# Placement of the routing scratch tensors in SBUF for the two MoE layers

A Trainium2 kernel in raw Bass, reviewed for correctness before it was run.

## The reference

~~~python
import jax, jax.numpy as jnp
from jax import lax
import numpy as np
D_MODEL = 1024
BATCH = 1
SEQ = 512
DEPTH = 2
N_MIXERS = 2
N_CONV_LAYERS = (DEPTH + 1) // 2
N_SGU_LAYERS = DEPTH // 2
CONV_WIDTH = 3
SGU_WIDTH = 2 * D_MODEL
SGU_HEADS = 8
SGU_HEAD_DIM = SGU_WIDTH // SGU_HEADS
CHUNK = 128
N_EXPERTS = 16
N_GROUPS = 4
EXPERTS_PER_GROUP = N_EXPERTS // N_GROUPS
TOP_K = 2
EXPERT_FF = D_MODEL // 2
DEEPNORM_ALPHA = (2 * DEPTH) ** 0.25
DEEPNORM_BETA = (8 * DEPTH) ** -0.25
LN_EPS = 1e-5
kernel_name = 'hybrid_conv_sgu_grouped_moe_deepnorm'
def layer_norm(x, g, b):
    xf = x.astype(jnp.float32)
    mu = jnp.mean(xf, axis=-1, keepdims=True)
    var = jnp.mean(jnp.square(xf - mu), axis=-1, keepdims=True)
    y = (xf - mu) * lax.rsqrt(var + LN_EPS)
    return (y * g.astype(jnp.float32) + b.astype(jnp.float32)).astype(x.dtype)
def short_conv_mixer(x, w_in, conv_w, w_out):
    d = x.shape[-1]
    bch = jnp.einsum('bsd,de->bse', x, w_in)
    b_gate, c_gate, h = jnp.split(bch, 3, axis=-1)
    z = lax.conv_general_dilated(
        c_gate * h, conv_w[:, None, :], window_strides=(1,),
        padding=[(CONV_WIDTH - 1, 0)],
        dimension_numbers=('NWC', 'WIO', 'NWC'), feature_group_count=d)
    return jnp.einsum('bsd,de->bse', b_gate * z, w_out)
def chunked_sgu_mixer(x, w_in, ln_g, ln_b, w_s, b_s, w_out):
    bn, s, _ = x.shape
    uv = jax.nn.gelu(jnp.einsum('bsd,de->bse', x, w_in), approximate=False)
    u, v = jnp.split(uv, 2, axis=-1)
    v = layer_norm(v, ln_g, ln_b)
    v = v.reshape(bn, s // CHUNK, CHUNK, SGU_HEADS, SGU_HEAD_DIM)
    causal = jnp.tril(jnp.ones((CHUNK, CHUNK), dtype=bool))
    w_causal = jnp.where(causal[None], w_s, 0)
    mixed = jnp.einsum('hij,bnjhc->bnihc', w_causal, v) + b_s.T[:, :, None]
    mixed = mixed.reshape(bn, s, SGU_WIDTH)
    return jnp.einsum('bsf,fd->bsd', u * mixed, w_out)
def grouped_moe(x, router_w, router_bias, w_gate, w_up, w_down):
    bn, s, d = x.shape
    xt = x.reshape(bn * s, d)
    logits = jnp.einsum('td,de->te', xt.astype(jnp.float32), router_w.astype(jnp.float32))
    scores = jax.nn.sigmoid(logits)
    biased = (scores + router_bias.astype(jnp.float32)).reshape(-1, N_GROUPS, EXPERTS_PER_GROUP)
    group_score = lax.top_k(biased, TOP_K)[0].sum(-1)
    group = jnp.argmax(group_score, axis=-1)
    in_group = jnp.take_along_axis(biased, group[:, None, None], axis=1)[:, 0]
    _, local_idx = lax.top_k(in_group, TOP_K)
    expert_idx = group[:, None] * EXPERTS_PER_GROUP + local_idx
    w = jnp.take_along_axis(scores, expert_idx, axis=1)
    w = w / jnp.sum(w, axis=-1, keepdims=True)
    gates = jnp.einsum('tk,tke->te', w, jax.nn.one_hot(expert_idx, N_EXPERTS, dtype=jnp.float32)).astype(x.dtype)
    y = jnp.zeros_like(xt)
    for e in range(N_EXPERTS):
        h = jax.nn.silu(xt @ w_gate[e]) * (xt @ w_up[e])
        y = y + gates[:, e:e + 1] * (h @ w_down[e])
    return y.reshape(bn, s, d)
def setup_inputs(seed: int = 0) -> dict:
    key = jax.random.key(seed)
    ks = jax.random.split(key, 20)
    f32 = jnp.float32
    D, E, F = D_MODEL, N_EXPERTS, EXPERT_FF
    nrm = lambda k, shape, scale: jax.random.normal(k, shape, f32) * scale
    return {
        'x': nrm(ks[0], (BATCH, SEQ, D), 1.0),
        'a_w_in': nrm(ks[1], (N_CONV_LAYERS, D, 3 * D), D ** -0.5),
        'a_conv_w': nrm(ks[2], (N_CONV_LAYERS, CONV_WIDTH, D), CONV_WIDTH ** -0.5),
        'a_w_out': nrm(ks[3], (N_CONV_LAYERS, D, D), D ** -0.5 * DEEPNORM_BETA),
        'b_w_in': nrm(ks[4], (N_SGU_LAYERS, D, 2 * SGU_WIDTH), D ** -0.5),
        'b_ln_g': 1.0 + nrm(ks[5], (N_SGU_LAYERS, SGU_WIDTH), 0.02),
        'b_ln_b': nrm(ks[6], (N_SGU_LAYERS, SGU_WIDTH), 0.02),
        'b_ws': nrm(ks[7], (N_SGU_LAYERS, SGU_HEADS, CHUNK, CHUNK), CHUNK ** -0.5),
        'b_bs': 1.0 + nrm(ks[8], (N_SGU_LAYERS, SGU_HEADS, CHUNK), 0.1),
        'b_w_out': nrm(ks[9], (N_SGU_LAYERS, SGU_WIDTH, D), SGU_WIDTH ** -0.5 * DEEPNORM_BETA),
        'router_w': nrm(ks[10], (D, E), D ** -0.5),
        'router_bias': nrm(ks[11], (E,), 0.01),
        'moe_w_gate': nrm(ks[12], (DEPTH, E, D, F), D ** -0.5),
        'moe_w_up': nrm(ks[13], (DEPTH, E, D, F), D ** -0.5),
        'moe_w_down': nrm(ks[14], (DEPTH, E, F, D), F ** -0.5 * DEEPNORM_BETA),
        'ln_mix_g': 1.0 + nrm(ks[15], (DEPTH, D), 0.02),
        'ln_mix_b': nrm(ks[16], (DEPTH, D), 0.02),
        'ln_ffn_g': 1.0 + nrm(ks[17], (DEPTH, D), 0.02),
        'ln_ffn_b': nrm(ks[18], (DEPTH, D), 0.02),
    }
def reference(x, a_w_in, a_conv_w, a_w_out, b_w_in, b_ln_g, b_ln_b, b_ws, b_bs, b_w_out,
              router_w, router_bias, moe_w_gate, moe_w_up, moe_w_down,
              ln_mix_g, ln_mix_b, ln_ffn_g, ln_ffn_b):
    for i in range(DEPTH):
        j = i // N_MIXERS
        if i % N_MIXERS == 0:
            m = short_conv_mixer(x, a_w_in[j], a_conv_w[j], a_w_out[j])
        else:
            m = chunked_sgu_mixer(x, b_w_in[j], b_ln_g[j], b_ln_b[j], b_ws[j], b_bs[j], b_w_out[j])
        x = layer_norm(DEEPNORM_ALPHA * x + m, ln_mix_g[i], ln_mix_b[i])
        f = grouped_moe(x, router_w, router_bias, moe_w_gate[i], moe_w_up[i], moe_w_down[i])
        x = layer_norm(DEEPNORM_ALPHA * x + f, ln_ffn_g[i], ln_ffn_b[i])
    return x
_drawn_inputs = setup_inputs
def setup_inputs(seed=0):
    import zlib
    import numpy as np
    out = dict(_drawn_inputs(seed))
    spreads = {}
    factors = {'b_ln_g': 3.956, 'b_ln_b': 5.588}
    for name, (base, spread) in spreads.items():
        noise = np.random.default_rng([zlib.crc32(name.encode()), seed]).standard_normal(out[name].shape)
        drawn = base * np.exp(spread * noise) if base else spread * noise
        out[name] = __import__('jax').numpy.asarray(drawn.astype(out[name].dtype))
    for name, factor in factors.items():
        out[name] = (out[name] * factor).astype(out[name].dtype)
    return out
~~~

## The kernel before

This version failed with a data race:

~~~text
RaceCondition: Single-core race (core 0)
WRITE(gates0_136) without proper synchronization with prior op WRITE(ffn_par_69) that updates par_in to 48, but this WRITE only waited on par_in >= 32. The prior op is SDMA packets on HWDGE queue of Activation (qActDynamicHW) engines 0,1,2,3,4,5,6,7,8,9,10,11,12,13,14,15 (#17 on engine 0).
Prior Instruction I-2239 : ACT DMACopy out=[dt.float32@ffn_par_69_set:[[2048, 128], [1, 1024]]] in=[dt.float32@in_ln_par_set+2048:[[0, 128], [1, 1024]]] queue=qActDynamicHW mode=Copy oob_is_err=True cce_op=AluOpType.bypass single_packet=False ant_dge_precooked=True  update:S[par_in]+=16
Current Instruction I-4200 : DVE TensorTensor out=[dt.float32@gates0_136_set:[[64, 128], [1, 64]]] in=[dt.float32@score_113_set:[[64, 128], [1, 64]], dt.bfloat16@sel_118_set:[[64, 128], [1, 64]]] op=AluOpType.mult  update:S[dve_step]++1
~~~

Parts that the change does not touch are left out, as marked.

~~~python
import concourse.bass as bass
from concourse import mybir
from contextlib import ExitStack
F32 = mybir.dt.float32
F32R = mybir.dt.float32r
BF16 = mybir.dt.bfloat16
I32 = mybir.dt.int32
ALU = mybir.AluOpType
ACT = mybir.ActivationFunctionType
AX = mybir.AxisListType
P = 128
D = 1024
S = 512
NT = S // P
KD = D // P
BANK = 512
E = 16
T = 112
TILES = -(-S // T)
G = 4
F = 512
KF = F // P
SGU = 2048
NC = SGU // P
H = 8
ALPHA = 4.0 ** 0.25
EPS = 1e-5
KB = 1024
UN = 1024
RING = 8
N_CONV = 3 * KD
CRING = 6
OUT0 = N_CONV
GU, DN = KD, KF
EU = GU + DN
MOE = [OUT0 + KD, 0]
U0 = MOE[0] + E * EU
V0 = U0 + NC
SO0 = V0 + 16
MOE[1] = SO0 + 16
UNITS = MOE[1] + E * EU
def gu0(layer, e):
    return MOE[layer] + (0 if e == 0 else GU + EU * (e - 1))
def dn0(layer, e):
    return MOE[layer] + (GU + EU * e + GU if e < E - 1 else GU + EU * e)
def slot_of(n):
    return n % CRING if n < N_CONV else (n + CRING - N_CONV % RING) % RING
def before(n):
    back = CRING if n < N_CONV else RING
    m = n - back
    return m if m >= 0 and slot_of(m) == slot_of(n) else None
def pool_owned():
    own = [False] * UNITS
    for layer in (0, 1):
        for k in (1, 3, 5, 7):
            own[gu0(layer, 0) + k] = True
        for e in range(1, E):
            own[gu0(layer, e) + 3] = True
        for e in range(E):
            own[dn0(layer, e) + 3] = True
    return own
POOL = pool_owned()
LO_DVE = [sum(not x for x in POOL[:n + 1]) for n in range(UNITS)]
LO_POOL = [sum(POOL[:n + 1]) for n in range(UNITS)]
INDEX = list(range(UNITS))
def pair_count():
    seen, out = [0] * (RING // 2), []
    for n in range(0, UNITS, 2):
        seen[slot_of(n) // 2] += 1
        out += [seen[slot_of(n) // 2]] * 2
    return out
PAIRS = pair_count()
def at(count, n, step, i):
    if isinstance(i, int):
        return count[n + step * i]
    return i * (count[n + step] - count[n]) + count[n]
class Chain:
    def __init__(self, eng, sem):
        self.eng, self.sem, self.n, self.i, self.per = eng, sem, 0, 0, 0
    def post(self, ins):
        ins.then_inc(self.sem, 1)
        self.n += 1
    def sync(self):
        self.eng.wait_ge(self.sem, self.n if isinstance(self.i, int) else self.i * self.per + self.n)
    def step(self, ins):
        self.post(ins)
        self.sync()
    def enter(self, i, per):
        self.i, self.per, self.start = i, per, self.n
    def leave(self, turns):
        assert self.n - self.start == self.per, (self.n - self.start, self.per)
        self.i, self.n = 0, self.start + self.per * turns
def plus(c, i, k=2):
    return k * i + c if isinstance(i, int) else i * k + c
def is_zero(n):
    return isinstance(n, int) and n == 0
def hybrid_decoder(nc, x, x_t, w_dense0, w_moe, w_dense1, conv_w, router_w, router_bias,
                   w_s, b_s, v_gain, v_bias, ln_par, out):
    ctx = ExitStack()
    with ctx:
        base = -(-nc.sbuf_base // 64) * 64
        top = [base]
        def place(name, shape, dt, offset=None):
            size = 2 if dt == BF16 else 4
            for d in shape[1:]:
                size *= d
            if offset is None:
                offset = top[0]
                top[0] += -(-size // 32) * 32
                assert top[0] <= nc.sbuf_usable_end, (name, top[0], nc.sbuf_usable_end)
            else:
                offset += zone
            return nc.alloc_sbuf_tensor_at(name, shape, dt, offset=offset)
        raw = place("raw", [P, RING, UN], F32)
        hi = place("hi", [P, RING, UN], F32R)
        lo = place("lo", [P, RING, UN], F32R)
        zone = top[0]
        top[0] += 96 * KB
        X = place("X", [P, NT, D], F32, 80 * KB)
        xT_hi = place("xT_hi", [P, KD, S], F32R, 0)
        xT_lo = place("xT_lo", [P, KD, S], F32R, 16 * KB)
        xT_raw = place("xT_raw", [P, KD, S], F32, 32 * KB)
        bz_hi = place("bz_hi", [P, KD, S], F32R, 32 * KB)
        bz_lo = place("bz_lo", [P, KD, S], F32R, 48 * KB)
        cgate = place("cgate", [P, S], F32, 64 * KB)
        ch = place("ch", [P, 2 + S], F32, 66 * KB)
        z = place("z", [P, S], F32, 69 * KB)
        U = place("U", [P, NC, S], F32, 32 * KB)
        V = place("V", [P, NC, NT, P], F32, 64 * KB)
        g2_hi = place("g2_hi", [P, NC // 2, S], F32R, 32 * KB)
        g2_lo = place("g2_lo", [P, NC // 2, S], F32R, 64 * KB)
        xTt = [place(f"xTt{l}", [P, KD, P], F32, o) for l, o in ((0, 8 * KB), (1, 56 * KB))]
        mix_par = [place(f"mix_par{l}", [P, 2, D], F32, o) for l, o in ((0, 72 * KB), (1, 48 * KB))]
        ffn_par = place("ffn_par", [P, 2, D], F32, 72 * KB)
        xg = place("xg", [P, 2, D], F32, 8 * KB)
        xgT_hi = place("xgT_hi", [P, KD, P], F32R, 16 * KB)
        xgT_lo = place("xgT_lo", [P, KD, P], F32R, 20 * KB)
        sgate = place("sgate", [P, F], F32, 24 * KB)
        hid = place("hid", [P, F], F32, 26 * KB)
        hT_hi = place("hT_hi", [P, KF, P], F32R, 28 * KB)
        hT_lo = place("hT_lo", [P, KF, P], F32R, 30 * KB)
        y = place("y", [P, 2, D], F32, 32 * KB)
        w_over = place("w_over", [P, 2, 2 * UN], F32, 40 * KB)
        y_over = place("y_over", [P, D], F32, 56 * KB)
        x_over = place("x_over", [P, KD, P], F32, 64 * KB)
        h_over = place("h_over", [P, KF, P], F32, 68 * KB)
        ident = place("ident", [P, P], F32)
        ones_f = place("ones_f", [P, P], F32, 68 * KB + 256)
        ones_b = place("ones_b", [P, P], BF16)
        tri = place("tri", [P, P], BF16)
        iota_s = place("iota_s", [P, P], BF16)
        tok_par = place("tok_par", [P, NT, E, 6], BF16)
        earlier = place("earlier", [P, G, G], F32)
        no_row = place("no_row", [P, 2], F32)
        eps = place("eps", [P, 1], F32)
        warm = place("warm", [P, 1], F32)
        rw = place("rw", [P, KD, E], F32)
        rbias = place("rbias", [P, E], F32)
        cw = place("cw", [P, KD, 3], F32)
        wcT_at = top[0]
        wcT = place("wcT", [P, H, P], F32)
        ws_sum_at = top[0]
        ws_sum = place("ws_sum", [P, H, P], F32)
        bsb_at = top[0] - zone
        bsb = place("bsb", [P, H, P], F32)
        vg = place("vg", [P, NC], F32)
        vb = place("vb", [P, NC], F32)
        stats = place("stats", [P, 2, 6], F32)
        hot = [[place(f"hot{l}_{t}", [P, E, T], BF16, o) for t, o in enumerate(offs)]
               for l, offs in ((0, (0, 4 * KB, 32 * KB, 36 * KB)),
                               (1, (60 * KB, ws_sum_at - zone, 32 * KB, 36 * KB)))]
        mv = place("mv", [P, NT, 2], F32)
        std = place("std", [P, NT], F32)
        rstd = place("rstd", [P, NT], F32)
        nmr = place("nmr", [P, NT], F32)
        score_at = top[0]
        score = place("score", [P, NT, E], F32)
        order = place("order", [P, NT, E], F32)
        rank1 = nc.alloc_sbuf_tensor_at("rank1", [P, P], F32, offset=score_at)
        v_parts = nc.alloc_sbuf_tensor_at("v_parts", [P, NT, 4, 6], F32, offset=score_at)
        most = place("most", [P, 2], I32)
        sel = place("sel", [P, NT, E], BF16, bsb_at)
        posm = place("posm", [P, NT, E], F32, bsb_at + 128)
        idx = place("idx", [P, E], I32, bsb_at + 384)
        idx_col = place("idx_col", [P, 2], I32, bsb_at + 448)
        out_col = place("out_col", [P, 1], I32, bsb_at + 480)
        slot_gate = place("slot_gate", [P, E], F32, bsb_at + 512)
        iota_i = place("iota_i", [P, P], I32, 71 * KB + 256)
        def scratch(layer):
            at_ = 70 * KB if layer == 0 else wcT_at - zone
            out = {}
            for name, shape, dt in (
                    ("sig", [E, P], F32),
                    ("biased", [P, E], F32),
                    ("beats", [P, G, G, 2, G], F32),
                    ("rank", [P, E], F32),
                    ("top2", [P, E], F32),
                    ("gsc", [P, G], F32),
                    ("gbeats", [P, G, 2, G], F32),
                    ("grank", [P, G], F32),
                    ("by_slot", [P, E, 6], F32),
                    ("most_f", [P, 1], F32),
                    ("gsum", [P, NT], F32),
                    ("gates", [P, NT, E], F32),
                    ("place_", [P, NT, E], F32)):
                size = 4
                for d in shape[1:]:
                    size *= d
                tensor = nc.alloc_sbuf_tensor_at(f"{name}{layer}", shape, dt, offset=zone + at_)
                at_ += -(-size // 32) * 32
                out[name] = tensor
            return out
        scr = [scratch(0), scratch(1)]
        ps = ctx.enter_context(nc.psum_tensor("ps", [P, 8, BANK], F32))
        x_rows = nc.dram_tensor("x_rows", [S, D], F32)
        x_mid = nc.dram_tensor("x_mid", [S, D], F32)
        acc = [nc.dram_tensor(f"acc{l}", [S + P, D], F32) for l in (0, 1)]
        def sem(name):
            return ctx.enter_context(nc.semaphore(name))
        raw_in = [sem(f"raw_in{s}") for s in range(RING // 2)]
        hi_ready = sem("hi_ready")
        lo_ready = sem("lo_ready")
        lo_ready_p = sem("lo_ready_p")
        unit_used = sem("unit_used")
        xt_in = [sem(f"xt_in{c}") for c in range(4)]
        x_in = sem("x_in")
        small_in = sem("small_in")
        ws_in = sem("ws_in")
        par_in = sem("par_in")
        consts = sem("consts")
        dve_step = sem("dve_step")
        pool_step = sem("pool_step")
        act_step = sem("act_step")
        xt_hi = sem("xt_hi")
        xt_lo = sem("xt_lo")
        ws_masked = sem("ws_masked")
        ws_tr = sem("ws_tr")
        ws_copied = sem("ws_copied")
        ws_summed = sem("ws_summed")
        c_ready = sem("c_ready")
        bz_ready = sem("bz_ready")
        bz_hi_ready = sem("bz_hi_ready")
        bz_lo_ready = sem("bz_lo_ready")
        mix_ready = sem("mix_ready")
        mix_taken = sem("mix_taken")
        var_ready = sem("var_ready")
        std_ready = sem("std_ready")
        normed = sem("normed")
        tr_ready = sem("tr_ready")
        tr_taken = sem("tr_taken")
        logit_ready = sem("logit_ready")
        sig_ready = sem("sig_ready")
        s_ready = sem("s_ready")
        sel_ready = sem("sel_ready")
        pos_ready = sem("pos_ready")
        hot_ready = sem("hot_ready")
        ids_ready = sem("ids_ready")
        idx_ready = sem("idx_ready")
        xrow_out = [sem(f"xrow_out{t}") for t in range(NT)]
        xmid_out = sem("xmid_out")
        out_done = sem("out_done")
        xg_in = [sem(f"xg_in{b}") for b in range(2)]
        xgT_ready = sem("xgT_ready")
        xgT_hi_ready = sem("xgT_hi_ready")
        xgT_lo_ready = sem("xgT_lo_ready")
        silu_ready = sem("silu_ready")
        hid_ready = sem("hid_ready")
        hT_ready = sem("hT_ready")
        hT_hi_ready = sem("hT_hi_ready")
        hT_lo_ready = sem("hT_lo_ready")
        y_copied = sem("y_copied")
        acc_out = sem("acc_out")
        y_out = sem("y_out")
        gates_done = sem("gates_done")
        gates_by_slot = sem("gates_by_slot")
        slot_gate_ready = sem("slot_gate_ready")
        acc_in = [sem(f"acc_in{t}") for t in range(NT)]
        u_copied = sem("u_copied")
        v_ready = sem("v_ready")
        v_copied = sem("v_copied")
        v_stats = sem("v_stats")
        v_root = sem("v_root")
        g_ready = sem("g_ready")
        bs_in = sem("bs_in")
        cnt_ready = sem("cnt_ready")
        most_ready = sem("most_ready")
        v_normed = sem("v_normed")
        v_normed_a = sem("v_normed_a")
        sg_ready = sem("sg_ready")
        sg_taken = sem("sg_taken")
        g_hi_ready = sem("g_hi_ready")
        g_lo_ready = sem("g_lo_ready")
        nh0_taken = sem("nh0_taken")
        x_back = sem("x_back")
        block = ctx.enter_context(nc.Block())
        def lo_sem(n):
            return lo_ready_p if POOL[n] else lo_ready
        def wait_lo(eng, n, step=0, i=0):
            eng.wait_ge(lo_sem(n), at(LO_POOL if POOL[n] else LO_DVE, n, step, i))
        def lo_count(eng, n, step, i, reg):
            value = at(LO_POOL if POOL[n] else LO_DVE, n, step, i)
            if isinstance(value, int):
                return value
            eng.reg_mov(reg, value)
            return reg
        def split_hi(act, n, step=0, i=0):
            s = slot_of(n)
            if n % 2 == 0:
                act.wait_ge(raw_in[s // 2], at(PAIRS, n, step, i) * 16)
            if before(n) is not None:
                act.wait_ge(unit_used, at(INDEX, before(n), step, i) + 1)
            nc.scalar.activation(hi[:, s, :], raw[:, s, :], ACT.Copy).then_inc(hi_ready, 1)
        def split_lo(eng, n, step=0, i=0, count=None):
            s = slot_of(n)
            eng.wait_ge(hi_ready, at(INDEX, n, step, i) + 1 if count is None else count)
            eng.tensor_tensor(lo[:, s, :], raw[:, s, :], hi[:, s, :], ALU.subtract) \
               .then_inc(lo_ready_p if POOL[n] else lo_ready, 1)
        def passes(out_, a_hi, a_lo, b_hi, b_lo, first, last):
            nc.tensor.matmul(out_, a_hi, b_hi, start=first, stop=False)
            nc.tensor.matmul(out_, a_hi, b_lo, start=False, stop=False)
            return nc.tensor.matmul(out_, a_lo, b_hi, start=False, stop=last)
        TRB = (2, 0)
        LGB = (4, 2)
        IDB = (5, 3)
        TR_MIX, TR_FFN = (0, 4 * NT), 2 * NT
        def tile_of(t, j):
            return t[:, j, :] if isinstance(j, int) else t[:, bass.ds(j, 1), :].rearrange("p a s -> p (a s)")
        def gated(j):
            if j < NC // 2:
                return xT_hi[:, j, :], xT_lo[:, j, :]
            return g2_hi[:, j - NC // 2, :], g2_lo[:, j - NC // 2, :]
        def slots_hot(eng, out_, pos, t):
            return eng.tensor_tensor(out_[:, :, :], iota_s[:, None, 0:T].to_broadcast([P, E, T]),
                                     pos[:, t, :, None].to_broadcast([P, E, T]), ALU.is_equal)
        def rows_by_slot(chain, layer):
            by = scr[layer]["by_slot"]
            chain.step(nc.vector.scalar_tensor_tensor(out=by[:, :, 0], in0=by[:, :, 2], scalar=no_row[:, 1:2],
                                                      in1=by[:, :, 0], op0=ALU.mult, op1=ALU.add))
            return nc.vector.scalar_tensor_tensor(out=idx[:, :], in0=by[:, :, 0], scalar=no_row[:, 0:1],
                                                  in1=by[:, :, 1], op0=ALU.add, op1=ALU.add)
        def gates_of_slots(chain, layer):
            by = scr[layer]["by_slot"]
            chain.step(nc.vector.tensor_tensor(by[:, :, 3], by[:, :, 3], by[:, :, 4], ALU.add))
            return nc.vector.tensor_tensor(slot_gate[:, :], by[:, :, 3], by[:, :, 5], ALU.add)
        def gather(pool, half, col):
            return pool.indirect_dma_start(
                out=xg[0:T, half, :], out_offset=None, in_=x_rows[:, :],
                in_offset=bass.IndirectOffsetOnAxis(ap=idx_col[0:T, col:col + 1], axis=0),
                bounds_check=S - 1, oob_is_err=False)
        def scatter(pool, layer, src, col):
            return pool.indirect_dma_start(
                out=acc[layer][:, :], out_offset=bass.IndirectOffsetOnAxis(ap=col, axis=0),
                in_=src, in_offset=None, compute_op=ALU.add)
        def slots(banks):
            return banks.rearrange("p b (k s) -> p (b k) s", s=P)[:, :, 0:T]
        class Over:
            def __init__(self, layer):
                def s(name):
                    return sem(f"over{layer}_{name}")
                self.dve, self.pool = s("dve"), s("pool")
                self.hot, self.ids, self.idx = s("hot"), s("ids"), s("idx")
                self.xg, self.tr, self.xo = s("xg"), s("tr"), s("xo")
                self.w, self.used = [s("w0"), s("w1")], s("used")
                self.silu, self.hid, self.hT, self.hTo = s("silu"), s("hid"), s("hT"), s("hTo")
                self.yo, self.out = s("yo"), s("out")
        over = [Over(0), Over(1)]
        EP = EU // 2
        def heavy(eng, layer):
            eng.wait_ge(most_ready, layer + 1)
            return eng.value_load(most[0:1, layer:layer + 1], min_val=0, max_val=S)
        def overflow_pool(pool, layer, spare):
            o, load = over[layer], heavy(pool, layer)
            chain = Chain(pool, o.pool)
            def expert(turn, e):
                q = e + E * (turn - 1)
                src = idx[:, e:e + 1] if isinstance(e, int) else idx[:, bass.ds(e, 1)]
                chain.step(nc.gpsimd.tensor_copy(idx_col[:, 0:1], src))
                used = q * EP
                if not isinstance(e, int):
                    pool.reg_mov(spare, used)
                    used = spare
                pool.wait_ge(xrow_out[0], 16 * (layer + 1))
                gather(pool, 0, 0).then_inc(o.xg, 16)
                for k in range(EP):
                    if k >= 2:
                        pool.wait_ge(o.used, q * EP + (k - 1))
                    elif not is_zero(q):
                        pool.wait_ge(o.used, used)
                    pool.dma_start(w_over[:, k % 2, :], w_moe[layer, e, k, :, :]).then_inc(o.w[k % 2], 16)
                pool.wait_ge(o.yo, q + 1)
                over_ = (q + 1) * 16
                if not isinstance(e, int):
                    pool.reg_mov(spare, over_)
                    over_ = spare
                pool.wait_ge(y_out, 16 * E * (layer + 1))
                scatter(pool, layer, y_over[0:T, :], idx_col[0:T, 0:1]).then_inc(o.out, 16)
                pool.wait_ge(o.out, over_)
            for turn in range(1, TILES):
                with pool.If(load > T * turn):
                    pool.wait_ge(xgT_ready, E * (layer + 1))
                    pool.wait_ge(o.idx, turn)
                    expert(turn, 0)
                    with pool.Fori(0, E - 1) as i:
                        chain.enter(i, 1)
                        expert(turn, i + 1)
                    chain.leave(E - 1)
        def overflow_dve(dve, layer):
            o, load = over[layer], heavy(dve, layer)
            chain = Chain(dve, o.dve)
            for turn in range(1, TILES):
                q0 = E * (turn - 1)
                with dve.If(load > T * turn):
# ... lines 413 to 420 left out
                    dve.wait_ge(o.ids, NT * turn)
                    chain.step(nc.vector.tensor_copy(scr[layer]["by_slot"][:, :, :],
                                                     ps[:, 7, 0:6 * E].rearrange("p (e a) -> p e a", a=6)))
                    dve.wait_ge(y_out, 16 * E * (layer + 1))
# ... lines 425 to 644 left out
        def _(act):
# ... lines 646 to 691 left out
            def router_in(layer, t):
                act.wait_ge(normed, 8 * layer + t + 1)
                act.dma_start(x_rows[t * P:(t + 1) * P, :], X[:, t, :]).then_inc(xrow_out[t], 16)
                for h in range(2):
                    act.wait_ge(tr_ready, TR_MIX[layer] + 2 * t + h + 1)
                    if h == 0 and t:
                        act.wait_ge(logit_ready, NT * layer + t)
                    copy(xTt[layer][:, 4 * h:4 * h + 4, :],
# ... lines 700 to 844 left out
            for j in range(NC):
                act.wait_ge(g_ready, j + 1)
                copy(gated(j)[0], U[:, j, :]).then_inc(g_hi_ready, 1)
                if j >= 3 and j % 2:
                    split_hi(act, SO0 + 8 + (j - 3) // 2)
            act.dma_start(X[:, :, :], x_mid.ap().rearrange("(t p) d -> p t d", p=P)).then_inc(x_back, 16)
# ... lines 851 to 860 left out
        def _(dve):
# ... lines 862 to 963 left out
            def route_ids(layer):
                dve.wait_ge(ids_ready, NT * layer + NT)
                chain.step(nc.vector.tensor_copy(scr[layer]["by_slot"][:, :, 0:3],
                                                 ps[:, IDB[layer], 0:3 * E].rearrange("p (e a) -> p e a", a=3)))
                rows_by_slot(chain, layer).then_inc(idx_ready, 1)
            def route_gates(layer):
                dve.wait_ge(cnt_ready, layer + 1)
                chain.step(nc.vector.reduce_max(scr[layer]["most_f"][:, :], ps[:, LGB[layer], 192:192 + E], axis=AX.X))
                nc.vector.tensor_copy(most[:, layer:layer + 1], scr[layer]["most_f"][:, :]).then_inc(most_ready, 1)
                gates, gsum = scr[layer]["gates"], scr[layer]["gsum"]
                chain.step(nc.vector.tensor_tensor(gates[:, :, :], score[:, :, :], sel[:, :, :], ALU.mult))
# ... lines 975 to 982 left out
            def slot_gates(layer):
                dve.wait_ge(gates_by_slot, layer + 1)
                chain.step(nc.vector.tensor_copy(scr[layer]["by_slot"][:, :, 3:6],
                                                 ps[:, 7, 0:3 * E].rearrange("p (e a) -> p e a", a=3)))
                gates_of_slots(chain, layer).then_inc(slot_gate_ready, 1)
# ... lines 988 to 1044 left out
            def combine(layer):
# ... lines 1046 to 1052 left out
                for t in range(NT):
                    dve.wait_ge(acc_in[t], 16 * (layer + 1))
                    norm(8 * layer + 4 + t, t, ffn_par, 2 + 2 * layer)
                    if layer == 0 and t:
                        x_lo(t - 1)
                if layer == 0:
# ... lines 1059 to 1093 left out
            for j in range(NC):
# ... lines 1095 to 1105 left out
                if j:
                    g_lo(j - 1)
                if j >= 4 and j % 2 == 0:
                    own_lo(SO0 + 8 + (j - 4) // 2)
            g_lo(NC - 1)
# ... lines 1111 to 1123 left out
        def _(pe):
# ... lines 1125 to 1135 left out
            def conv_tile(c, i=0):
# ... lines 1137 to 1139 left out
                for g in range(3):
# ... lines 1141 to 1143 left out
                    for k in range(KD):
                        if c == 0 and g == 0 and k % 2 == 0:
                            pe.wait_ge(xt_lo, k // 2 + 1)
                        w = slice(k * P, (k + 1) * P)
# ... lines 1148 to 1155 left out
            def mix(layer, t, between):
# ... lines 1157 to 1161 left out
                for m, (k, h, n) in enumerate(steps):
                    s = slot_of(n)
                    if layer == 0:
                        if t == 0 and h == 0:
                            pe.wait_ge(bz_lo_ready, k + 1)
                            wait_lo(pe, n)
                        if t == 1 and m == 0:
                            pe.wait_ge(bz_ready, KD)
                        if t > 1 and m == 0:
                            pe.wait_ge(mix_taken, t - 1)
                        a_hi, a_lo = bz_hi[:, k, tok], bz_lo[:, k, tok]
# ... lines 1173 to 1175 left out
                    else:
                        if t == 0 and k % 2 == 0:
                            wait_lo(pe, n)
                        a_hi, a_lo = (part[:, tok] for part in gated(k))
# ... lines 1180 to 1182 left out
                    ins = passes(ps[:, bank, :], a_hi, a_lo, hi[:, s, cols], lo[:, s, cols], first, last)
                    if t == NT - 1 and last_of_unit:
                        ins.then_inc(unit_used, 1)
                    elif t < NT - 1 and m == len(steps) - 1:
                        ins.then_inc(mix_ready, 1)
                    if m % 4 == 3:
# ... lines 1189 to 1215 left out
            def sum_by_slot(onehot, bank, t, first, n):
                for e in range(E):
                    ins = nc.tensor.matmul(ps[0:T, bank, n * e:n * (e + 1)], onehot[:, e, :],
                                           tok_par[:, t, e, first:first + n],
                                           start=(t == 0 and e == 0), stop=(t == NT - 1), skip_group_check=True)
                return ins
            def gates_to_slots(layer):
# ... lines 1223 to 1226 left out
            def mix_and_route(layer):
                T = lambda t: lambda: turn_tile(8 * layer + t, t, TRB[layer])
                L = lambda t: lambda: logits(layer, t)
                B = lambda t: lambda: by_token(layer, t)
                C = lambda t: lambda: positions(layer, t)
                I = lambda t: lambda: ids(layer, t)
# ... lines 1233 to 1327 left out
            for nb in range(4):
                for m in range(4):
                    n, s = V0 + 4 * nb + m, slot_of(V0 + 4 * nb + m)
                    wait_lo(pe, n)
                    for kk in range(2):
                        k = 2 * m + kk
                        for t in range(NT):
                            if nb >= 2 and k == 0:
                                pe.wait_ge(v_copied, NT * (nb - 2) + t + 1)
                            tok, cols = slice(t * P, (t + 1) * P), slice(kk * BANK, (kk + 1) * BANK)
                            ins = passes(ps[:, (nb % 2) * 4 + t, :], xT_hi[:, k, tok], xT_lo[:, k, tok],
                                         hi[:, s, cols], lo[:, s, cols], k == 0, k == KD - 1)
                            if k == KD - 1 and t < NT - 1:
                                ins.then_inc(v_ready, 1)
                    ins.then_inc(unit_used, 1)
# ... lines 1343 to 1374 left out
def kernel(**inputs):
# ... lines 1376 to 1408 left out
    for name, v in data.items():
        v = np.ascontiguousarray(v)
        arrays["in_" + name] = v
        args.append(nc.dram_tensor("in_" + name, v.shape, mybir.dt.from_np(v.dtype), kind="ExternalInput").ap())
    out = nc.dram_tensor("out", [S, D], F32, kind="ExternalOutput").ap()
# ... lines 1414 to 1417 left out
~~~

## The change

The routing scratch of layer 0 starts at 70 KB of the shared zone, and its last tensors reach past 72 KB, where the layer norm parameters are loaded. The change keeps the small early tensors there, with `most_f` placed directly after `grank`. It moves `by_slot`, `gsum`, `gates` and `place_` of layer 0 to 60 KB, a part of the zone that the first MoE does not use. Layer 1 keeps its scratch in the old `wcT` storage, with two tensors swapped.

~~~diff
--- before.py
+++ after.py
@@ -197,16 +197,18 @@
                     ("top2", [P, E], F32),
                     ("gsc", [P, G], F32),
                     ("gbeats", [P, G, 2, G], F32),
                     ("grank", [P, G], F32),
+                    ("most_f", [P, 1], F32),
                     ("by_slot", [P, E, 6], F32),
-                    ("most_f", [P, 1], F32),
                     ("gsum", [P, NT], F32),
                     ("gates", [P, NT, E], F32),
                     ("place_", [P, NT, E], F32)):
                 size = 4
                 for d in shape[1:]:
                     size *= d
+                if name == "by_slot" and layer == 0:
+                    at_ = 60 * KB
                 tensor = nc.alloc_sbuf_tensor_at(f"{name}{layer}", shape, dt, offset=zone + at_)
                 at_ += -(-size // 32) * 32
                 out[name] = tensor
             return out
~~~

## The check

The check is the build for the chip, then a run in the instruction-level simulator with its race detector on. The run must end, and the outputs must be finite and agree with the reference within bounds. The ways it can end:

A. it passes
B. a data race: two accesses to the same memory (SBUF, PSUM or DRAM) that nothing orders, a PSUM bank conflict among them
C. a semaphore race: a wait that different increments can meet, or an increment or clear that is not ordered with a wait and can change what the wait sees
D. deadlock or hang: instructions wait on each other for ever, whether the build finds the cycle, the simulator stops, or the run times out
E. NaN or inf turns up in an output or on the way
F. wrong values: finite, but they differ from the reference by more than the check allows
G. a read of memory that was never written or still holds another tile's data, or an access out of bounds
H. the build refuses the kernel: no space, an operand or instruction that the hardware rules do not allow, or a check of the builder such as low-precision accumulation
I. the chip stops the program with an error

## The review, before the run

**The reported overlap.** From 70 KB (71680) the sizes are `sig` 512, `biased` 64, `beats` 512, `rank` 64, `top2` 64, `gsc` 32, `gbeats` 128 and `grank` 32, which ends at 73088. Before, `by_slot` took 384 bytes, `most_f` 32 and `gsum` 32, so `gates` lay at 73536–73792. `ffn_par` and `mix_par0` start at 72 KB = 73728, so 64 bytes of `gates` and all of `place_` lay inside them. That matches the report.

Now `most_f` ends at 73120. Nothing of layer 0's scratch reaches 73728, so the reported pair is gone.

**New bytes.** At 61440 (60 KB): `by_slot` to 61824, `gsum` to 61856, `gates` to 62112, `place_` to 62368. All starts are multiples of 32.

Other tenants of that range:
- `bz_lo` (48–64 KB): the bytes are `bz_lo[:, 6, 0:232]`, so token tiles 0 and 1 of k = 6.
- `U` (32–64 KB): the bytes are in `U[:, 14, :]`, layer 1.
- `hot1_0` (60–63.5 KB): layer 1.

Neighbours that stop short: `y_over` and `xTt1` end at 60 KB, `w_over` and `mix_par1` at 56 KB, `hot0_3` at 39.5 KB. `x_over` and `V` begin at 64 KB. The range is therefore free during the first MoE, the overflow path included.

**Against `bz_lo`.** PE reads it in `mix(0, t)`.
- `by_slot` is first written after `dve.wait_ge(ids_ready, NT * layer + NT)`, which needs routing of all four tiles and hence all four mixes.
- `gates` and `gsum` come after `dve.wait_ge(cnt_ready, layer + 1)`. The counts also need tile 3's selection, which depends on `mix(0, 3)`.
- The writer of `bz_lo` is ordered through `pe.wait_ge(bz_lo_ready, k + 1)` and the same PE-to-DVE semaphores.

**The least trusted place** is `place_`, whose uses are in omitted lines.
- If only the overflow turns use it, it is written long after the mixes.
- If it is written per tile, it covers columns 168–231 of `bz_lo[6]`, which only `mix(0, 1)` reads. A write for tile 0 would need `positions(0, 0)` to follow `mix(0, 1)` on PE. That is likely, because tile 0 must first be normalised, transposed, scored and selected.
- The earlier report named `gates`, although all of `place_` lay under `ffn_par`. That favours the overflow-only reading.

**Against layer 1.** `U` is produced from matmuls on the `xT` halves, which are split during or after `combine(0)`. DVE's last uses of the layer 0 scratch (`slot_gates`, overflow) come earlier in its program. `hot1_0` is later still.

**`most_f` at 73088.** `iota_i` (72960–73472) shares these bytes. It is startup data, and `by_slot` had this address before with the same kind of order. `z` ends at 72704.

**Layer 1 scratch.** The override needs `layer == 0`. The total stays 2368 bytes inside the 4096 of `wcT`, and the swap only exchanges two neighbours.

**Same-engine dependencies.** The reduction into `most_f` and the `gates` product go through `chain.step`. No instruction or semaphore count changed, so deadlock and semaphore races gain no new cause.

**Values and uninitialised reads.** `by_slot` columns 0:3 and 3:6 are each copied from PSUM before use, and nothing relied on the old address. The move also stops `gates` and `place_` from overwriting norm parameters. Bounds and build limits are unaffected, because the range lies inside the reserved 96 KB zone.

**Residual risk.** The earlier run stopped in layer 0's routing, so that run did not exercise the code after it. Another aliasing race later in the program is the main alternative.

Chances: A 0.62, B 0.19, C 0.02, D 0.04, E 0.02, F 0.06, G 0.02, H 0.02, I 0.01.

Forecast: A

## The result

The version passed the check.

## Why

**The reported pair.** The earlier run is the strongest evidence. It stopped because `gates0_136` and `ffn_par_69` were both written with only `par_in >= 32` between them. Counted from 70 KB (71680), the old list put `gates` at 73536–73792, while `ffn_par` starts at 72 KB = 73728. The last 64 bytes of `gates` and all of `place_` lay in `ffn_par`. The diff adds no wait and changes only addresses. Layer 0's early part now ends with `most_f` at 73120, and `gates` lies at 61856–62112. The two writes no longer share a byte, so no order is needed.

**Old use of the new bytes.** 61440–62368 is `bz_lo[:, 6, 0:232]`, which PE reads in `mix`.
- `by_slot` is written after `dve.wait_ge(ids_ready, NT * layer + NT)`, which is 4 for layer 0, one per token tile.
- `gates` comes from `score[:, :, :], sel[:, :, :]`. It needs tile 3's score, which needs `mix(0, 3)`, the last reader of `bz_lo`.

Several links of that path are left out, but the race detector accepted it.

**Other tenants.** `w_over` and `mix_par1` end at 56 KB, `y_over` and `xTt1` at 60 KB; `x_over` and `V` begin at 64 KB. So the overflow buffers do not touch the range either. `U[:, 14, :]` and `hot1_0` do share it, but both belong to layer 1. If the matmuls for `U` read the `xT` halves, as the printed ones for `V` do, they depend on a part that DVE, by the name, makes in `combine` through `x_lo(t - 1)`; `hot1_0` belongs to layer 1's routing, later still. That is the likely order after DVE's last reads of layer 0's scratch; the lines that write `U` are not shown.

**`most_f`.** It now shares bytes with `iota_i` (72960–73472). `by_slot` lay over those bytes before. The reduction into it follows `dve.wait_ge(cnt_ready, layer + 1)`, late in routing.

**Layer 1.** The guard `layer == 0` keeps its scratch in `wcT`: 2368 of 4096 bytes, with two neighbours exchanged.

**Slips that would bring a new overlap (not run).** Without `and layer == 0`, layer 1's `by_slot` and `gates` would fall inside `hot1_0` (60–63.5 KB), which holds the one-hot rows for tile 0. With 56 KB in place of 60 KB, `by_slot` would lie in `y_over` and `xTt1`. With 64 KB it would lie in `x_over`, which the names place in the overflow path.

**Not settled.** The writer of `place_` is not shown. It covers columns 168–231 of `bz_lo[6]`, which only `mix(0, 1)` reads. The pass says its accesses were ordered in this run, not by which wait. Nor is it shown whether any expert got more than `T` = 112 tokens, so the `dve.If(load > T * turn)` turns may not have run. Moving `by_slot` alone would also have brought `place_` to an end at 73664, below 73728; that variant is not run.

## On a chip

The pass covers one set of inputs in the simulator. By the code, `dve.If(load > T * turn)` and `pool.If(load > T * turn)` depend on those inputs, so the overflow turns may be untested. Nothing shown is a run on a chip.

## The review in hindsight

The forecast was right. The deciding step was to compute every address on both sides of the change. That showed layer 0's scratch ending below 73728 and listed the tenants of 60 KB by byte, down to `bz_lo[:, 6, 0:232]`, with the wait that puts `by_slot` after the mixes.

One inference was weak. The review took the report naming `gates` as a sign that `place_` is used only in overflow: "That favours the overflow-only reading." A run stops at its first report. An earlier `place_` write could have been properly ordered before the `ffn_par` load and never reported. The report says nothing about when `place_` is written, and the second branch in that paragraph (a PE order for `positions(0, 0)` against `mix(0, 1)`) had to carry the case.

The order of `U` after layer 0's scratch was likewise argued from likely program order; the lines that would close it are left out. The 0.19 kept for another data race was a fair price for that.

## What to carry to other kernels

When a race is cured by moving a tensor, work out the byte range of every tensor packed after it, old and new, since one reset of a running offset moves them all. Then list each tenant of the new range, with sub-tile and columns, and find the wait that puts the last access of the earlier tenant before the first write of the later one, both for the tenant before the moved tensor and for the one after it. If tensors for several layers come from one function, check that the move applies only to the layer whose neighbours were checked.
